# A change to a kernel

A Trainium2 kernel in raw Bass. Each change is traced through the code before it is run; then its result is given, and at the end why.

## The inputs

From the reference program:

~~~python
D_MODEL = 1024
BATCH = 1
SEQ = 256
DEPTH = 2
DEC_BATCH = 8
DEC_SEQ = 4
PAST_LEN = 1024
PAGE_SIZE = 128
N_EVEN = (DEPTH + 1) // 2
N_ODD = DEPTH // 2
HD_A = 64
D_A = D_MODEL // 2
H_A = D_A // HD_A
MOBA_BLOCK = 256
MOBA_TOPK = 3
Q_CHUNK = 16
N_BUCKETS = 32
MAX_DISTANCE = 128
C_CONV = D_MODEL // 2
CONV_W = 31
D_IN_EVEN = 3 * D_A + 2 * C_CONV
D_MIX_EVEN = D_A + C_CONV
D_GM = D_MODEL
GM_CHUNK = 128
G_C = 8
CG = D_GM // G_C
N_MEM = 256
H_X = 4
HD_X = D_MODEL // H_X
N_EXPERTS = 16
N_GROUPS = 4
EPG = N_EXPERTS // N_GROUPS
TOP_K = 2
D_FF = 512
ALPHA = (2 * DEPTH) ** 0.25
BETA = (8 * DEPTH) ** -0.25
LN_EPS = 1e-5
kernel_name = 'hybrid_moba_conv_gmlp_moe_decoder_step'
~~~

The reference program's inputs, by name, type and shape:

~~~text
x_prompt: float32 [1, 256, 1024]
x_sample: float32 [8, 4, 1024]
cache_k: float32 [1, 80, 128, 8, 64]
cache_v: float32 [1, 80, 128, 8, 64]
state_conv: float32 [1, 8, 30, 512]
cache_mem_k: float32 [2, 8, 256, 4, 256]
cache_mem_v: float32 [2, 8, 256, 4, 256]
page_table: int32 [8, 8]
mem_prompt: float32 [1, 256, 1024]
rel_bias: float32 [32, 8]
w_in_even: float32 [1, 1024, 2560]
conv_w: float32 [1, 31, 512]
conv_b: float32 [1, 512]
conv_ln_g: float32 [1, 512]
conv_ln_b: float32 [1, 512]
w_out_even: float32 [1, 1024, 1024]
w_in_odd: float32 [1, 1024, 2048]
sgu_ln_g: float32 [1, 1024]
sgu_ln_b: float32 [1, 1024]
sgu_w: float32 [1, 8, 128, 128]
sgu_b: float32 [1, 8, 128]
w_out_odd: float32 [1, 1024, 1024]
w_xq: float32 [2, 1024, 1024]
w_xkv: float32 [2, 1024, 2048]
w_xo: float32 [2, 1024, 1024]
w_router: float32 [1024, 16]
router_bias: float32 [16]
w_exp_gate: float32 [2, 16, 1024, 512]
w_exp_up: float32 [2, 16, 1024, 512]
w_exp_down: float32 [2, 16, 512, 1024]
ln_g: float32 [2, 3, 1024]
ln_b: float32 [2, 3, 1024]
~~~

## The kernel

This version passes the check below. Parts that the changes do not touch are left out, as marked.

~~~python
from contextlib import ExitStack
import numpy as np
import concourse.bass as bass
from concourse import mybir
ALU = mybir.AluOpType
ACT = mybir.ActivationFunctionType
X = mybir.AxisListType.X
F32 = mybir.dt.float32
I32 = mybir.dt.int32
BF16 = mybir.dt.bfloat16
P = 128
D = 1024
SEQ = 256
DB, DS = 8, 4
NTOK = SEQ + DB * DS
S0 = SEQ
DEPTH = 2
PAST, PAGE = 1024, 128
NPAGE = PAST // PAGE
# ... lines 20 to 22 left out
NB_BUCKET, MAXDIST = 32, 128
NMEM, HX, HDX = 256, 4, 256
NE, NG, EPG, DFF = 16, 4, 4, 512
FT = D // P
ALPHA = (2 * DEPTH) ** 0.25
# ... lines 28 to 30 left out
SLOTS = 6
KSTEPS, XSTEPS = 16, 8
PROMPT_SCORES_AFTER, PROMPT_VALUES_AFTER, MEMORY_VALUES_AFTER = 1, 10, 5
# ... lines 34 to 45 stand in the diff
def bucket(n):
    n = np.maximum(n, 0)
    half = NB_BUCKET // 2
# ... lines 49 to 52 left out
def shape_constants():
    c = np.zeros((P, NCONST), np.float32)
    c[:, C_ID:C_ID + P] = np.eye(P)
    row = np.arange(P)
# ... lines 57 to 68 left out
    c[32:, C_ONCE + 32:C_ONCE + 48] = 0
    c[:, C_LIMIT:C_LIMIT + NFURTHER] = CAP * np.arange(1, NFURTHER + 1) + 0.5
    c[:, C_PLACE:C_PLACE + NE] = CAP * np.arange(NE)
# ... lines 72 to 77 stand in the diff
        t[32 * j + bucket(n)[n >= 0], T_OH4 + np.arange(380)[n >= 0]] = 1
        k = np.arange(PAST)
# ... lines 80 to 84 left out
def unit_order():
# ... lines 86 to 89 left out
    for l in range(DEPTH):
# ... lines 91 to 96 left out
        u += [("memK", l, g, h) for g in range(2) for h in range(2)]
        u += [("memV", l, g, t) for g in range(2) for t in range(2)]
# ... lines 99 to 105 stand in the diff
def tile_order():
    t = []
    def add(stage, n, owners):
        t.extend((stage, i, owners[i % len(owners)]) for i in range(n))
# ... lines 110 to 150 left out
    for l in range(DEPTH):
# ... lines 152 to 190 left out
        if l + 1 < DEPTH:
            t.append((f"mk{l + 1}", 0, "s"))
        add(f"router{l}", 1, "s")
        add(f"xtok{l}", 6, "s")
# ... lines 195 to 201 stand in the diff
    return t
# ... lines 203 to 205 left out
def build(nc, x_prompt, x_sample, cache_k, cache_v, state_conv, cache_mem_k, cache_mem_v, page_table,
# ... lines 207 to 212 left out
    UIDX = {u: i for i, u in enumerate(units)}
# ... lines 214 to 222 left out
    with ExitStack() as ctx:
        def sb(name, shape, dt=F32):
            return ctx.enter_context(nc.sbuf_tensor(name, shape, dt))
# ... lines 226 to 235 stand in the diff
        parT = sb("parT", [P, FT, 14])
        cparT = sb("cparT", [P, 4, 34])
        wrt = sb("wrt", [P, FT, NE])
# ... lines 239 to 244 left out
        psS = ctx.enter_context(nc.psum_tensor("psS", [P, 2, 512], F32))
        psN = ctx.enter_context(nc.psum_tensor("psN", [P, 512], F32))
        psV = ctx.enter_context(nc.psum_tensor("psV", [P, 512], F32))
        def view(off, *shape):
            n = int(np.prod(shape))
            v = arena[:, off:off + n]
            if len(shape) == 2:
                return v.rearrange("p (a b) -> p a b", b=shape[1])
# ... lines 253 to 260 stand in the diff
        prow = view(1536, 1024)
# ... lines 262 to 267 left out
        xtok = view(7168, 3, 1024)
# ... lines 269 to 273 left out
        kT = view(12472, 4, NTOK)
        vtok = view(13624, 3, 512)
# ... lines 276 to 282 stand in the diff
        tab16 = rs[:, 0:190].bitcast(BF16)
# ... lines 284 to 295 left out
        XPT = view(10240, 2, 512)
# ... lines 297 to 306 stand in the diff
        PICK = view(11664, 3, NE)
        MORE = view(11712, NE)
        BASE = view(11728, NE)
        SCAN = view(11744, NE)
        ROW = view(11760, 2, 3)
        WT = view(11766, 2, 3)
        IDX = arena[:, 11772:11778].bitcast(I32).rearrange("p (a b) -> p a b", b=3)
# ... lines 314 to 316 left out
        STEPI, LASTI = arena[:, 11812:11844].bitcast(I32), arena[:, 11844:11845].bitcast(I32)
        STATS = view(11848, 3, 2, 6)
        MV = view(11884, 3, 2)
        VE, SD, RS, NM = (view(11890 + 3 * i, 3) for i in range(4))
        ones = view(11904, P)
# ... lines 322 to 332 stand in the diff
        vT = view(0, 8, NTOK)
# ... lines 334 to 338 left out
        rows_of = [P, P, DB * DS]
        def dram(name, *shape):
            return nc.dram_tensor(name, shape, F32, kind="Internal").ap()
        by_slot = dram("by_slot", NROW, D)
        unit_in = [sem(f"unit_in{i}") for i in range(SLOTS)]
        values_used = sem("values_used")
        acc_full = sem("acc_full")
# ... lines 346 to 363 left out
        scores_read = sem("scores_read")
# ... lines 365 to 383 left out
        mem_in = [sem(f"mem_in{l}") for l in range(DEPTH)]
        qx_ready = sem("qx_ready")
# ... lines 386 to 401 stand in the diff
        norm_ready = sem("token_norm_ready")
# ... lines 403 to 406 left out
        y_left = sem("y_left")
# ... lines 408 to 413 stand in the diff
                self.h = sem(f"{tag}_h")
                self.turned = sem(f"{tag}_h_turned")
                self.ht = sem(f"{tag}_ht")
                self.down = sem(f"{tag}_down")
# ... lines 418 to 425 stand in the diff
        out_even = sem("out_even")
        out_mem = sem("out_mem")
        out_rest = sem("out_rest")
# ... lines 429 to 431 left out
        def slot_rows(c):
            return bass.ds(nc.s_assert_within(CAP * c, 0, NROW - CAP,
                                              skip_runtime_bounds_check_because="there are at most NCHUNK chunks"), CAP)
        def ACC(stage, i):
            return acc[:, TIDX[stage, i] % NACC, :]
        def full(eng, stage, i):
            eng.wait_ge(acc_full, FILLED[TIDX[stage, i] + 1])
# ... lines 439 to 441 left out
        def bank_free(pe, stage, i):
            n = TIDX[stage, i] - NACC
            while n >= 0 and OWNER[n] == "-":
                n -= NACC
            if n >= 0:
                pe.wait_ge(*emptied_by(n))
        def evacuated(eng, stage, i):
            eng.wait_ge(*emptied_by(TIDX[stage, i]))
# ... lines 450 to 452 left out
        def owned(who, stage, n):
# ... lines 454 to 466 stand in the diff
            return 8 * turn_of(nth)
# ... lines 468 to 484 left out
        def slot_free(sp, u):
            if u < SLOTS:
# ... lines 487 to 493 stand in the diff
                full(sp, *READER[k])
        block = ctx.enter_context(nc.Block())
        @block.sync
        def _(sp):
            sp.dma_start(xtok[:, 0:2, :], x_prompt[0].rearrange("(t p) d -> p t d", p=P)).then_inc(in_x, 16)
            sp.dma_start(xtok[0:32, 2, :], x_sample.rearrange("b s d -> (b s) d")).then_inc(in_x, 16)
            sp.dma_start(pages[:, :], page_table.rearrange("(a b) n -> a (b n)", a=1)).then_inc(in_pages, 16)
            def mat(w, n):
                return w[:, 512 * n:512 * n + 512].rearrange("(k p) n -> p k n", p=P)
            def load(u, dst8):
                kind = units[u]
                s = unit_in[u % SLOTS]
                if kind[0] in "KV":
                    cache = cache_k if kind[0] == "K" else cache_v
                    _, g, c = kind
                    for b4 in range(4):
                        for t in range(2):
                            at = (4 * g + b4) * NPAGE + 2 * c + t
                            page = sp.value_load(pages[0:1, at:at + 1], min_val=0, max_val=NPHYS - 1)
                            sp.dma_start(dst8[:, 2 * b4 + t, :],
                                         cache[0, bass.ds(page, 1)].rearrange("a t h d -> (a t) (h d)")).then_inc(s, 16)
                    return
                if kind[0] == "memK":
                    _, l, g, h = kind
                    d4 = slot(u).rearrange("p (b t n) -> p b t n", b=4, t=2)
                    for b4 in range(4):
                        rows = cache_mem_k[l, 4 * g + b4].rearrange("(t p) h d -> p t (h d)", p=P)
                        sp.dma_start(d4[:, b4], rows[:, :, 512 * h:512 * h + 512]).then_inc(s, 16)
                    return
                if kind[0] == "memV":
                    _, l, g, t = kind
                    d4 = slot(u).rearrange("p (b n) -> p b n", b=4)
                    for b4 in range(4):
                        rows = cache_mem_v[l, 4 * g + b4].rearrange("(t p) h d -> p t (h d)", p=P)
                        sp.dma_start(d4[:, b4], rows[:, t, :]).then_inc(s, 16)
# ... lines 529 to 533 left out
                else:
                    _, l, n = kind
                    src = mat({"out": (w_out_even, w_out_odd)[l][0], "xkv": w_xkv[l], "xq": w_xq[l],
                               "xo": w_xo[l]}[kind[0]], n)
                sp.dma_start(dst8, src).then_inc(s, 16)
            u = 0
            while u < len(units):
                if units[u] == ("K", 0, 0):
                    sp.wait_ge(in_pages, 16)
                if u == UIDX["V", 0, 0] + SLOTS:
                    sp.wait_ge(kt_read, KSTEPS)
                    sp.dma_start(memtok[0], mem_prompt[0].rearrange("(t p) d -> p t d", p=P)).then_inc(mem_in[0], 16)
                if units[u][0] != "moe":
                    slot_free(sp, u)
                    load(u, slot(u).rearrange("p (k n) -> p k n", k=8))
# ... lines 549 to 578 stand in the diff
                return pe.matmul(out, lhsT, rhs, start=first, stop=last)
            def project(stage, u, rhs, j0, ready=None, cols=NTOK, order=tuple(range(8))):
                W = slot(u).rearrange("p (k n) -> p k n", k=8)
                arrived(pe, u)
                for j in range(4):
# ... lines 584 to 589 left out
                    last.then_inc(acc_full, 1)
            def mean_tile(stage, zz, w1, n, ready):
# ... lines 592 to 595 left out
                last.then_inc(acc_full, 1)
            pe.wait_ge(in_const, 16)
            pe.wait_ge(in_x, 32)
            for i in range(8):
# ... lines 600 to 603 left out
                last.then_inc(acc_full, 1)
# ... lines 605 to 609 left out
            W = slot(2).rearrange("p (k n) -> p k n", k=8)
# ... lines 611 to 806 left out
            def cross(l):
# ... lines 808 to 905 left out
                for i in range(4):
# ... lines 907 to 912 left out
                    last.then_inc(acc_full, 1)
                if l + 1 < DEPTH:
                    memory_turned(l + 1)
# ... lines 916 to 941 stand in the diff
                bank_free(pe, f"router{l}", 0)
                for t, r in enumerate(rows_of):
# ... lines 944 to 948 left out
                last.then_inc(acc_full, 1)
                for i in range(6):
                    t, half = i // 2, i % 2
# ... lines 952 to 955 left out
                    last.then_inc(acc_full, 1)
# ... lines 957 to 960 left out
                for t in (3, 0, 1, 2):
                    for s_ in range(min(t + 1, 3)):
                        last = mm(R[:, NE * t:NE * t + NE], cst[:, C_BEFORE:C_BEFORE + P] if s_ == t else ones,
                                  MASK[:, s_, :], s_ == 0, s_ == min(t, 2))
# ... lines 965 to 1020 stand in the diff
                        bank_free(pe, f"xf{l}", f)
                        for t, r in enumerate(rows_of):
# ... lines 1023 to 1025 left out
                        last.then_inc(acc_full, 1)
            for l in range(DEPTH):
                if l:
# ... lines 1029 to 1033 left out
                    mean_tile("vvar", mixT, ones_d[:, :], 8, lambda k: pe.wait_ge(sq_v, k // 2 + 1))
                    pe.wait_ge(w_masked, 1)
                    for i in range(2):
# ... lines 1037 to 1039 left out
                        last.then_inc(acc_full, 1)
# ... lines 1041 to 1045 left out
                    last.then_inc(acc_full, 1)
                    for i in range(6):
                        t, half = i // 2, i % 2
# ... lines 1049 to 1080 left out
        def evac(eng, who, stage, n, body):
            for i in owned(who, stage, n):
                full(eng, stage, i)
                body(i, ACC(stage, i)).then_inc(emptied[who], 1)
# ... lines 1085 to 1092 left out
        def common(eng, who):
            copy, scale = copier(eng, who), scaler(eng, who)
            def rows(i):
                return P if i < 2 else 32
            def xkt(l, i):
                for n in (4 * i + 1, 4 * i + 3):
                    if OWNER[TIDX[f"xkt{l}", n]] != who:
# ... lines 1100 to 1106 stand in the diff
            def kt(i, between=lambda n: None):
                for n in (4 * i + 1, 4 * i + 3):
                    full(eng, "kt", n)
                    if i >= 2:
                        eng.wait_ge(kt_read, i - 1)
                    copy(KT[:, i % 2, n % 4 - 1:n % 4 + 1, :], two_banks("kt", n)).then_inc(emptied[who], 1)
                    between(n)
            def cnew_left(l):
                eng.wait_ge(out_rest, 16 * (5, 6)[l])
            return dict(
# ... lines 1117 to 1130 left out
                mk=lambda l: evac(eng, who, f"mk{l}", 4, lambda i, a: copy(
# ... lines 1132 to 1135 left out
                mktok=lambda l: cnew_left(l) or evac(eng, who, f"mktok{l}", 4, lambda i, a: copy(
                    mktok[l][:, i // 2, 512 * (i % 2):512 * (i % 2) + 512], a)),
                xq=lambda l: evac(eng, who, f"xq{l}", 8, lambda i, a: scale(qT[:, i, :], a[:, 0:NTOK], HDX ** -0.5)),
# ... lines 1139 to 1147 stand in the diff
        def sample_rows(eng, who, g):
            copy = copier(eng, who)
            full(eng, f"pvt{g}", 0)
# ... lines 1151 to 1157 left out
            ins.then_inc(emptied[who], 1)
        def ptpo(eng, who, table, l=None):
            copy = copier(eng, who)
# ... lines 1161 to 1180 left out
        def _(dve):
            steps = [0]
            def link(ins):
                steps[0] += 1
                ins.then_inc(dve_step, 1)
                dve.wait_ge(dve_step, steps[0])
# ... lines 1187 to 1338 left out
            for l in range(DEPTH):
# ... lines 1340 to 1401 left out
                def mem_rows(g):
                    dve.wait_ge(values_used, 8 + 4 * l + 2 * g + 2)
                    dve.tensor_copy(XPV[:, 1, :], psN[:, :]).then_inc(xpv_ready, 1)
# ... lines 1405 to 1424 left out
                if l + 1 < DEPTH:
                    cm["memT"](l + 1)
# ... lines 1427 to 1432 stand in the diff
                sc, sel, cmp_ = RT[:, 48:96], RT[:, 96:144], RT[:, 144:336]
# ... lines 1434 to 1473 left out
                dve.tensor_tensor(POS, R[:, 0:48].rearrange("p (t e) -> p t e", t=3),
                                  BASE.unsqueeze(1).to_broadcast([P, 3, NE]), ALU.add).then_inc(emptied["v"], 1)
                evacuated(dve, f"rank{l}", 0)
                link(dve.tensor_tensor(POS, POS, MASK, ALU.mult))
# ... lines 1478 to 1492 stand in the diff
                link(dve.reciprocal(mx, mx))
                link(dve.tensor_tensor(COMB, tmp.rearrange("p (t e) -> p t e", t=3),
                                       mx.unsqueeze(2).to_broadcast([P, 3, NE]), ALU.mult))
                for pick in range(2):
# ... lines 1497 to 1528 stand in the diff
                    dve.wait_ge(gathered[t], 32 * (l + 1))
                    link(dve.scalar_tensor_tensor(out=YA[0:r, t, :], in0=YA[0:r, t, :], scalar=WT[0:r, 0, t:t + 1],
                                                  in1=XTOK[0:r, t, :], op0=ALU.mult, op1=ALU.add))
# ... lines 1532 to 1563 left out
        def _(act):
# ... lines 1565 to 1652 left out
            def norm_rows(l, t):
                r = rows_of[t]
                act.wait_ge(norm_ready, 3 * l + t + 1)
                act.activation(YA[0:r, t, :], YA[0:r, t, :], ACT.Identity, bias=NM[0:r, t:t + 1],
                               scale=RS[0:r, t:t + 1]).then_inc(normed, 1)
            for l in range(DEPTH):
# ... lines 1659 to 1697 left out
                def mem_rows(g):
                    act.wait_ge(values_used, 8 + 4 * l + 2 * g + 2)
                    act.activation(XPV[:, 0, :], psV[:, :], ACT.Copy).then_inc(xpv_ready, 1)
# ... lines 1701 to 1717 left out
                    .then_inc(emptied["s"], 1)
# ... lines 1719 to 1742 stand in the diff
                    act.wait_ge(var_ready, 3 * l + t + 1)
# ... lines 1744 to 1751 left out
                if l + 1 < DEPTH:
                    evac(act, "s", f"xf{l}", 8, lambda f, a: act.activation(
                        xT[:, f, :], a[:, 0:NTOK], ACT.Identity, bias=parT[:, f, 3 * l + 8:3 * l + 9],
                        scale=parT[:, f, 3 * l + 2:3 * l + 3]))
        @block.gpsimd
        def _(pool):
# ... lines 1758 to 1767 left out
            pool.dma_start(rbias[:, :], router_bias.rearrange("(a e) -> a e", a=1).to_broadcast([P, NE])).then_inc(in_misc, 16)
# ... lines 1769 to 1787 left out
            pool.dma_start(new_conv_prompt[0, 0], cnew[0:30, 0, :]).then_inc(out_rest, 16)
            pool.dma_start(new_conv_sample[0, :, 26:30, :], cnew[0:32, 1, :]).then_inc(out_rest, 16)
# ... lines 1790 to 1806 left out
            for l in range(DEPTH):
                if l:
                    evacuated(pool, "vtok", 4), evacuated(pool, "vtok", 5)
# ... lines 1810 to 1848 stand in the diff
                    for pick, to in ((0, YA), (1, YB)):
                        pool.indirect_dma_start(to[0:r, t, :], None, by_slot,
                                                bass.IndirectOffsetOnAxis(IDX[0:r, pick, t:t + 1], 0)).then_inc(gathered[t], 16)
                if l == 0:
# ... lines 1853 to 1860 left out
                    pool.tensor_copy(W4R, W4.unsqueeze(2).to_broadcast([DS, 8, DB, DS])).then_inc(w_masked, 1)
# ... lines 1862 to 1872 left out
            pool.dma_start(y_prompt[0].rearrange("(t p) d -> p t d", p=P), YA[:, 0:2, :]).then_inc(out_rest, 16)
# ... lines 1874 to 1884 left out
def kernel(**inputs):
# ... lines 1886 to 1892 left out
    for name in _INS + list(consts):
        a = _np.ascontiguousarray(inputs[name] if name in inputs else consts[name])
        arrays[f"in_{name}"] = a
        args.append(nc.dram_tensor(f"in_{name}", a.shape, _mybir.dt.from_np(a.dtype), kind="ExternalInput").ap())
    for i, shape in enumerate(_OUTS):
        args.append(nc.dram_tensor(f"out_{i}", shape, _mybir.dt.float32, kind="ExternalOutput").ap())
# ... lines 1899 to 1901 left out
~~~

## The check

Each version is built for the chip and then run in the instruction-level simulator with its race detector on. The run must end, and the outputs must be finite and agree with the reference within bounds. A version can fail by a data race, a semaphore race, a deadlock, NaN or inf, wrong values, a read of memory that it has not written, or a refusal by the build. The simulator fills memory that was never written with NaN and refuses most reads of bytes that still belong to an earlier tile.

## Change 1, to the kernel above

~~~diff
--- before.py
+++ after.py
@@ -34,12 +34,12 @@
 UNIT = 8 * 512
 NACC = 4
 C_ID, C_OWN, C_IDX, C_FIRST, C_TRI = 0, 128, 192, 196, 200
-C_BEFORE, C_ONCE, C_LIMIT, C_PLACE, C_BLOCK, C_REP = 216, 344, 392, 400, 416, 448
-NCONST = 480
+C_BEFORE, C_ONCE, C_LIMIT, C_PLACE, C_BLOCK, C_REP, C_ROW = 216, 344, 392, 400, 416, 448, 480
+NCONST = 512
 CAP = 32
 NCHUNK = NE + (2 * NTOK - NE) // CAP
 NROW = CAP * NCHUNK
-NXT = -(-NROW // P)
+SETS = 3
 NFURTHER = -(-NTOK // CAP) - 1
 T_OH4, T_OHS = 0, 380
 NTABLE = 380 + PAST + DB * DS
@@ -72,6 +72,7 @@
     r = np.arange(32)
     c[:32, C_BLOCK:C_BLOCK + 32] = (r[:, None] // 4 == r[None, :] // 4) & (r[:, None] <= r[None, :])
     c[:4, C_REP:C_REP + 32] = np.tile(np.eye(4), 8)
+    c[:, C_ROW:C_ROW + CAP] = np.arange(CAP)
     t = np.zeros((P, NTABLE), np.float32)
     for j in range(4):
         n = np.arange(380) - 252 + 128 - j
@@ -99,7 +100,7 @@
         u += [("xo", l, n) for n in range(2)]
         if l + 1 < DEPTH:
             u += [("xkv", l + 1, n) for n in range(2)]
-        u += [("moe", l, n) for n in range(3 * NE)]
+        u += [("moe", l, n) for n in range(SLOTS)]
         if l + 1 < DEPTH:
             u += [("xkv", l + 1, n) for n in range(2, 4)]
     return u
@@ -195,7 +196,6 @@
         add(f"rank{l}", 1, "v")
         if l + 1 < DEPTH:
             t += [(f"mk{l + 1}", n, "s") for n in (1, 2, 3)]
-        add(f"xg{l}", 2 * NXT, "vs")
         if l + 1 < DEPTH:
             add(f"mv{l + 1}", 4, "s")
             add(f"xf{l}", 8, "vs")
@@ -226,10 +226,8 @@
         def sem(name):
             return ctx.enter_context(nc.semaphore(name))
         ring = sb("ring", [P, SLOTS, UNIT])
-        xT = sb("xT", [P, FT, NTOK])
-        zT = sb("zT", [P, FT, NTOK])
-        mixT = sb("mixT", [P, FT, NTOK])
-        qT = sb("qT", [P, FT, NTOK])
+        feats = sb("feats", [P, 4 * FT * NTOK])
+        xT, zT, mixT, qT = (feats[:, FT * NTOK * i:FT * NTOK * (i + 1)].rearrange("p (f m) -> p f m", f=FT) for i in range(4))
         arena = sb("arena", [P, 17408])
         cst = sb("cst", [P, NCONST])
         ones_d = sb("ones_d", [P, P])
@@ -253,8 +251,6 @@
             if len(shape) == 3:
                 return v.rearrange("p (a b c) -> p a b c", b=shape[1], c=shape[2])
             return v
-        def flat(t, a, b):
-            return t.rearrange("p f m -> p (f m)")[:, 0:a * b].rearrange("p (a b) -> p a b", b=b)
         ident = cst[:, C_ID:C_ID + P]
         KT = view(0, 8, 512).rearrange("p (s b) m -> p s b m", s=2)
         tab = view(0, NTABLE)
@@ -276,7 +272,6 @@
         SBIAS = view(15160, 1024)
         OBIAS = view(16184, 2, 32)
         PTP = view(16248, 2, 384)
-        NOUGHT = SBIAS
         RB4 = view(17016, 32)
         SBL = view(17048, 128)
         ucmp = std[:, 0:128].rearrange("p (f m) -> p f m", f=4)
@@ -297,10 +292,9 @@
         QX = [arena[:, a:a + 2048].rearrange("p (b f m) -> p b f m", f=8, m=32) for a in (11264, 4096)]
         MKT = [[view(13312, 4, 512), view(15360, 4, 512)], [view(2048, 4, 512), view(15104, 4, 512)]]
         memtok = [view(2048, 2, 1024), view(8448, 2, 1024)]
-        XE = view(0, FT, NROW)
+        EXTRA = [arena[:, 0:UNIT], arena[:, UNIT:2 * UNIT], feats[:, 2 * FT * NTOK:2 * FT * NTOK + UNIT]]
         YA, YB = view(0, 3, 1024), view(3072, 3, 1024)
         XTOK = view(8448, 3, 1024)
-        XROWS = [flat(b, 2, 1024) for b in (zT, mixT, qT)]
         POS = view(11520, 3, NE)
         COMB = view(11568, 3, NE)
         MASK = view(11616, 3, NE)
@@ -322,11 +316,14 @@
         OVER = view(12032, NE, NFURTHER)
         RT = arena[:, 12128:12128 + 672]
         work = zT.rearrange("p f m -> p (f m)")
-        XS = work[:, 0:256].rearrange("p (f m) -> p f m", m=CAP)
-        SG = work[:, 256:512]
-        H = work[:, 512:768]
-        HT = work[:, 768:896].rearrange("p (j m) -> p j m", j=2)
-        YS = work[0:CAP, 896:1920]
+        XS = work[:, 0:256].rearrange("p (j m) -> p j m", j=2)
+        XR = work[:, 256:512]
+        SG = work[:, 512:768]
+        H = work[:, 768:1024]
+        HT = work[:, 1024:1152].rearrange("p (j m) -> p j m", j=2)
+        YS = work[:, 1152:1664]
+        PT, EQA, EQB = (work[:, 1664 + 96 * i:1760 + 96 * i].rearrange("p (t m) -> p t m", m=CAP) for i in range(3))
+        LEFT = work[:, 1952:1958].rearrange("p (a b) -> p a b", b=3)
         W4 = arena[0:DS, 10496:10528].rearrange("p (g t) -> p g t", g=8)
         W4R = arena[0:DS, 10528:10784].rearrange("p (g b t) -> p g b t", g=8, b=DB)
         GAMMA, BETA = view(12800, 1024), view(13824, 1024)
@@ -386,16 +383,11 @@
         comb_ready = sem("comb_ready")
         ranks_ready = sem("ranks_ready")
         scores_set = sem("router_scores_set")
-        slots_ready = sem("slots_ready")
-        scattered = sem("scattered")
-        nought = sem("nought_set")
-        slots_zero = sem("slots_zero")
-        rows_in = [sem(f"rows_in{i}") for i in range(3)]
+        extra_in = [sem(f"extra_in{i}") for i in range(3)]
         ones_ready = sem("rank_ones_ready")
         steps_ready = sem("steps_ready")
         x_scaled = sem("x_scaled")
-        gate_up_used = sem("gate_up_used")
-        down_used = sem("down_used")
+        expert_used = sem("expert_used")
         gathered = [sem(f"gathered{t}") for t in range(3)]
         var_ready = sem("token_var_ready")
         sd_ready = sem("token_sd_ready")
@@ -408,6 +400,11 @@
         y_right = sem("y_right")
         class Chunks:
             def __init__(self, tag):
+                self.table = sem(f"{tag}_table")
+                self.compared = sem(f"{tag}_compared")
+                self.picked = sem(f"{tag}_picked")
+                self.rows_out = sem(f"{tag}_rows_out")
+                self.rows_turned = sem(f"{tag}_rows_turned")
                 self.rows = sem(f"{tag}_x_rows")
                 self.gate_up = sem(f"{tag}_gate_up")
                 self.silu = sem(f"{tag}_silu")
@@ -418,8 +415,6 @@
                 self.y = sem(f"{tag}_y")
                 self.stored = sem(f"{tag}_y_stored")
         chunks = [Chunks(f"chunk{l}") for l in range(DEPTH)]
-        def matrix_done(sp, j, n):
-            sp.wait_ge((gate_up_used, gate_up_used, down_used)[j], n)
         g_in = sem("gmlp_in")
         w_masked = sem("w_masked")
         mixed = sem("mixed")
@@ -454,13 +449,19 @@
             return [i for i in range(n) if OWNER[TIDX[stage, i]] == who]
         def slot(u):
             return ring[:, u % SLOTS, :]
-        LANDED = []
+        def experts_in(j):
+            return -(-(NE - j // 3) // SETS)
+        LANDED, BEFORE = [], []
         total = [0] * SLOTS
         for n, k in enumerate(units):
-            total[n % SLOTS] += 16 * (8 if k[0] in "KV" else 4 if k[0][:3] == "mem" else 1)
+            BEFORE.append(total[n % SLOTS])
+            total[n % SLOTS] += 16 * (8 if k[0] in "KV" else 4 if k[0][:3] == "mem" else experts_in(k[2]) if k[0] == "moe" else 1)
             LANDED.append(total[n % SLOTS])
-        def arrived(eng, u, more=0):
-            eng.wait_ge(unit_in[u % SLOTS], LANDED[u] + more)
+        def arrived(eng, u):
+            eng.wait_ge(unit_in[u % SLOTS], LANDED[u])
+        def place(l, p, j):
+            u = UIDX["moe", l, 3 * p + j] if p < 2 else None
+            return (slot(u), unit_in[u % SLOTS], BEFORE[u]) if p < 2 else (EXTRA[j], extra_in[j], 16 * experts_in(6) * l)
         def turn_of(nth):
             return 2 * (nth // 3) + nth % 3
         def xr(nth):
@@ -487,7 +488,8 @@
                 return
             k = units[u - SLOTS]
             if k[0] == "moe":
-                matrix_done(sp, k[2] % 3, NE * k[1] + k[2] // 3 + 1)
+                p = k[2] // 3
+                sp.wait_ge(expert_used, NE * k[1] + p + 1 + SETS * (experts_in(3 * p) - 1))
             elif k[0] in ("V", "memV"):
                 sp.wait_ge(values_used, 4 * k[1] + k[2] + 1 if k[0] == "V" else 8 + 4 * k[1] + 2 * k[2] + k[3] + 1)
             else:
@@ -549,30 +551,26 @@
                     u += 1
                     continue
                 l = units[u][1]
-                def expert_pair(i, first):
-                    for j in range(6):
-                        if first:
-                            slot_free(sp, u + j)
-                        else:
-                            matrix_done(sp, j % 3, NE * l + j // 3 - 1 + 2 * i)
-                        e = 2 * i + j // 3
-                        w = (w_exp_gate, w_exp_up, w_exp_down)[j % 3]
-                        k = 8 if j % 3 < 2 else 4
-                        sp.dma_start(slot(u + j).rearrange("p (k n) -> p k n", k=k),
-                                     w[l, bass.ds(e, 1)].rearrange("a (k p) n -> p (a k) n", p=P))\
-                          .then_inc(unit_in[(u + j) % SLOTS], 16)
-                expert_pair(0, True)
-                sp.wait_ge(scattered, 16 * 6 * (l + 1))
-                for n in range(3):
-                    sp.dma_start(XROWS[n], by_slot[256 * n:256 * n + 256].rearrange("(t p) d -> p t d", p=P))\
-                      .then_inc(rows_in[n], 16)
-                full(sp, f"xg{l}", 3)
-                sp.dma_start(XROWS[0], by_slot[768:1024].rearrange("(t p) d -> p t d", p=P)).then_inc(rows_in[0], 16)
-                full(sp, f"xg{l}", 5)
-                sp.dma_start(XROWS[1][0:NROW - 1024, 0, :], by_slot[1024:NROW]).then_inc(rows_in[1], 16)
-                with sp.Fori(1, NE // 2) as i:
-                    expert_pair(i, False)
-                u += 3 * NE
+                def expert(e, p, n):
+                    for j in range(3):
+                        where, landed, _ = place(l, p, j)
+                        w = (w_exp_gate, w_exp_up, w_exp_down)[j]
+                        sp.dma_start(where.rearrange("p (k n) -> p k n", k=(8, 8, 4)[j]),
+                                     w[l, bass.ds(e, 1)].rearrange("a (k p) n -> p (a k) n", p=P)).then_inc(landed, 16)
+                for p in range(2):
+                    for j in range(3):
+                        slot_free(sp, u + 3 * p + j)
+                    expert(p, p, 0)
+                full(sp, f"var{3 * l + 1}", 0)
+                sp.wait_ge(out_mem, 32 * (l + 1))
+                expert(2, 2, 0)
+                with sp.Fori(1, NE // SETS) as n:
+                    for p in range(SETS):
+                        sp.wait_ge(expert_used, NE * l + 1 + p + SETS * (n - 1))
+                        expert(SETS * n + p, p, n)
+                sp.wait_ge(expert_used, NE * l + NE - SETS)
+                expert(NE - 1, 0, NE // SETS)
+                u += SLOTS
         @block.tensor
         def _(pe):
             def mm(out, lhsT, rhs, first, last):
@@ -916,26 +914,37 @@
                 mean_tile(f"var{nth}", mixT, ones_d[:, :], 8, lambda k: pe.wait_ge(squared, 4 * turn_of(nth) + k // 2 + 1))
                 if l + 1 < DEPTH:
                     memory_keys(l + 1, (0,))
+            def pick(S, c):
+                pe.wait_ge(S.table, c + 1)
+                for t in range(3):
+                    for q in range(4):
+                        last = mm(psN[32 * q:32 * q + 32, 0:256], PT[:, t, :], XTOK[:, t, 256 * q:256 * q + 256], t == 0, t == 2)
+                last.then_inc(S.picked, 1)
+            def turn_picked(S, c):
+                pe.wait_ge(S.rows_out, c + 1)
+                for j in range(2):
+                    last = pe.transpose(psN[:, P * j:P * j + P], XR[:, P * j:P * j + P], ident)
+                last.then_inc(S.rows_turned, 1)
             def gate_and_up(S, c, Wg, Wu):
                 pe.wait_ge(S.rows, c + 1)
                 for k in range(8):
                     for q in range(4):
-                        last = mm(psS[32 * q:32 * q + 32, 0, 0:256], XS[:, k, :],
+                        last = mm(psS[32 * q:32 * q + 32, 0, 0:256], XS[:, k % 2, 32 * (k // 2):32 * (k // 2) + 32],
                                   (Wg, Wu)[q // 2][:, k, 256 * (q % 2):256 * (q % 2) + 256], k == 0, k == 7)
                 last.then_inc(S.gate_up, 1)
             def turn_h(S, c):
                 pe.wait_ge(S.h, c + 1)
+                pe.wait_ge(S.y, c + 1)
                 for j in range(2):
-                    last = pe.transpose(psN[:, P * j:P * j + P], H[:, P * j:P * j + P], ident)
+                    last = pe.transpose(psV[:, P * j:P * j + P], H[:, P * j:P * j + P], ident)
                 last.then_inc(S.turned, 1)
             def down(S, c, Wd):
-                pe.wait_ge(S.y, c + 1)
                 pe.wait_ge(S.ht, c + 1)
                 for k in range(4):
                     for q in range(4):
                         last = mm(psV[32 * q:32 * q + 32, 0:256], HT[:, k % 2, 32 * (k // 2):32 * (k // 2) + 32],
                                   Wd[:, k, 256 * q:256 * q + 256], k == 0, k == 3)
-                return last.then_inc(S.down, 1)
+                last.then_inc(S.down, 1)
             def mark(signal):
                 mm(acc[0:32, 3, 511:512], ident[:, 0:32], ident[:, 0:1], True, True).then_inc(signal, 1)
             def experts(l):
@@ -965,56 +974,35 @@
                 last.then_inc(acc_full, 1)
                 if l + 1 < DEPTH:
                     memory_keys(l + 1, (1, 2, 3))
-                for i in range(2 * NXT):
-                    t, half = i // 2, i % 2
-                    r = min(P, NROW - P * t)
-                    if half == 0 and t % 2 == 0:
-                        pe.wait_ge(rows_in[t // 2 % 3], 16 * (1 + t // 6 + (2 * l if t // 2 % 3 < 2 else l)))
-                    bank_free(pe, f"xg{l}", i)
-                    for f in range(4):
-                        at = 512 * half + P * f
-                        last = pe.transpose(ACC(f"xg{l}", i)[:, P * f:P * f + r], XROWS[t // 2 % 3][0:r, t % 2, at:at + P],
-                                            ident[0:r, 0:r])
-                    last.then_inc(acc_full, 1)
-                for i in range(2 * NXT):
-                    evacuated(pe, f"xg{l}", i)
+                S = chunks[l]
+                pick(S, 0)
+                turn_picked(S, 0)
+                def expert(e, p, n):
+                    W = []
+                    for j in range(3):
+                        where, landed, before = place(l, p, j)
+                        W.append(where.rearrange("p (k n) -> p k n", k=(8, 8, 4)[j]))
+                        pe.wait_ge(landed, before + 16 + 16 * n)
+                    extra = pe.value_load(STEPI[0:1, bass.ds(2 * e, 1)], min_val=0, max_val=NFURTHER)
+                    first = pe.value_load(STEPI[0:1, bass.ds(2 * e + 1, 1)], min_val=0, max_val=NCHUNK - 1)
+                    with pe.Fori(0, extra + 1) as j:
+                        c = first + j
+                        gate_and_up(S, c, W[0], W[1])
+                        pick(S, c + 1)
+                        turn_h(S, c)
+                        turn_picked(S, c + 1)
+                        down(S, c, W[2])
+                    mark(expert_used)
                 pe.wait_ge(steps_ready, l + 1)
-                S = chunks[l]
-                u0 = UIDX["moe", l, 0]
-                def matrices(e):
-                    return [slot(u0 + 3 * (e % 2) + j).rearrange("p (k n) -> p k n", k=(8, 8, 4)[j]) for j in range(3)]
-                def expert_in(e, j, pairs_on):
-                    arrived(pe, u0 + 3 * (e % 2) + j, 16 * pairs_on)
-                def expert(e, n, i, into):
-                    Wg, Wu, Wd = matrices(e)
-                    extra = pe.value_load(STEPI[0:1, bass.ds(2 * n, 1)], min_val=0, max_val=NFURTHER)
-                    first = pe.value_load(STEPI[0:1, bass.ds(2 * n + 1, 1)], min_val=0, max_val=NCHUNK - 1)
-                    expert_in(e, 2, i)
-                    with pe.If(extra > 0):
-                        with pe.Fori(0, extra) as j:
-                            c = first + j
-                            gate_and_up(S, c + 1, Wg, Wu)
-                            down(S, c, Wd)
-                            turn_h(S, c + 1)
-                    c = first + extra
-                    mark(gate_up_used)
-                    if into is not None:
-                        Ng, Nu, _ = matrices(e + 1)
-                        expert_in(e + 1, 0, into), expert_in(e + 1, 1, into)
-                        gate_and_up(S, c + 1, Ng, Nu)
-                    down(S, c, Wd)
-                    mark(down_used)
-                    if into is not None:
-                        turn_h(S, c + 1)
-                Wg, Wu, _ = matrices(0)
-                expert_in(0, 0, 0), expert_in(0, 1, 0)
-                gate_and_up(S, 0, Wg, Wu)
-                turn_h(S, 0)
-                with pe.Fori(0, NE // 2 - 1) as i:
-                    expert(0, 2 * i, i, i)
-                    expert(1, 2 * i + 1, i, i + 1)
-                expert(0, NE - 2, NE // 2 - 1, NE // 2 - 1)
-                expert(1, NE - 1, NE // 2 - 1, None)
+                for i in range(3 if l + 1 < DEPTH else 0):
+                    evacuated(pe, f"mk{l + 1}", i + 1)
+                for i in range(6):
+                    evacuated(pe, f"xtok{l}", i)
+                evacuated(pe, f"rank{l}", 0)
+                with pe.Fori(0, NE // SETS) as n:
+                    for p in range(SETS):
+                        expert(SETS * n + p, p, n)
+                expert(NE - 1, 0, NE // SETS)
                 if l + 1 < DEPTH:
                     memory_values(l + 1)
                     for f in range(8):
@@ -1100,7 +1088,8 @@
                         continue
                     full(eng, f"xkt{l}", n)
                     if l == 0 and i == 0:
-                        eng.wait_ge(slots_zero, 16 * NXT)
+                        eng.wait_ge(scores_read, 2)
+                        eng.wait_ge(out_rest, 16 * 5)
                     if 8 * l + i >= 2:
                         eng.wait_ge(xk_read, 8 * l + max(i - 1, 0))
                     copy(MKT[l][i % 2][:, n % 4 - 1:n % 4 + 1, :], two_banks(f"xkt{l}", n)).then_inc(emptied[who], 1)
@@ -1139,9 +1128,6 @@
                 xkt=xkt,
                 xtok=lambda l: evac(eng, who, f"xtok{l}", 6, lambda i, a: copy(
                     XTOK[0:rows_of[i // 2], i // 2, 512 * (i % 2):512 * (i % 2) + 512], a[0:rows_of[i // 2], :])),
-                xg=lambda l: evac(eng, who, f"xg{l}", 2 * NXT, lambda i, a: copy(
-                    XE[:, 4 * (i % 2):4 * (i % 2) + 4, P * (i // 2):min(P * (i // 2) + P, NROW)],
-                    a.rearrange("p (f m) -> p f m", f=4)[:, :, 0:min(P, NROW - P * (i // 2))])),
                 vtok=lambda: evac(eng, who, "vtok", 6, lambda i, a: copy(
                     gvtok[0:rows(i // 2), i // 2, 512 * (i % 2):512 * (i % 2) + 512], a[0:rows(i // 2), :])),
             )
@@ -1427,6 +1413,8 @@
                 normalise(3 * l + 1)
                 dve.memset(RT[:, 48:96], 1.0).then_inc(scores_set, 1)
                 dve.memset(ones, 1.0).then_inc(ones_ready, 1)
+                dve.memset(XTOK[32:64, 2, :], 0.0)
+                dve.memset(XTOK[64:128, 2, :], 0.0)
                 dve.memset(MV, 0.0).then_inc(chunks[l].y, 1)
                 evacuated(dve, f"router{l}", 0)
                 dve.wait_ge(in_misc, 16)
@@ -1478,15 +1466,27 @@
                 dve.tensor_reduce(ROW[:, 0, :], POS, X, ALU.max)
                 link(dve.tensor_reduce(ROW[:, 1, :], POS, X, ALU.add))
                 link(dve.tensor_tensor(ROW[:, 1, :], ROW[:, 1, :], ROW[:, 0, :], ALU.subtract))
-                dve.tensor_copy(IDX, ROW).then_inc(slots_ready, 1)
+                S = chunks[l]
+                row = cst[:, C_ROW:C_ROW + CAP].unsqueeze(1).to_broadcast([P, 3, CAP])
+                def table(c):
+                    dve.wait_ge(S.table, c)
+                    compare(c)
+                def compare(c):
+                    dve.tensor_tensor(EQA, LEFT[:, 0, :].unsqueeze(2).to_broadcast([P, 3, CAP]), row, ALU.is_equal)
+                    dve.tensor_tensor(EQB, LEFT[:, 1, :].unsqueeze(2).to_broadcast([P, 3, CAP]), row, ALU.is_equal)                       .then_inc(S.compared, 1)
+                    dve.wait_ge(S.compared, c + 1)
+                    dve.tensor_tensor(PT, EQA, EQB, ALU.add)
+                    dve.tensor_scalar(LEFT, LEFT, -float(CAP), None, ALU.add).then_inc(S.table, 1)
+                link(dve.tensor_copy(LEFT, ROW))
+                compare(0)
                 link(dve.tensor_copy(STEPS.rearrange("p (e j) -> p e j", j=2)[:, :, 0], MORE))
                 link(dve.tensor_scalar(STEPS.rearrange("p (e j) -> p e j", j=2)[:, :, 1], BASE, 1.0 / CAP, None, ALU.mult))
                 link(dve.tensor_tensor(LASTF, MORE[:, NE - 1:NE], STEPS[:, 2 * NE - 1:2 * NE], ALU.add))
+                dve.tensor_copy(IDX, ROW)
                 dve.tensor_copy(STEPI, STEPS)
                 dve.tensor_copy(LASTI, LASTF).then_inc(steps_ready, 1)
-                dve.wait_ge(out_mem, 32 * (l + 1))
-                cm["xg"](l)
-                full(dve, f"xg{l}", 2 * NXT - 1)
+                dve.wait_ge(S.picked, 1)
+                table(1)
                 dve.memset(H[0:64, :], 0.0)
                 link(dve.tensor_tensor(tmp, sc, top, ALU.mult))
                 link(dve.tensor_reduce(mx, tmp.rearrange("p (t e) -> p t e", t=3), X, ALU.add))
@@ -1497,32 +1497,24 @@
                     link(dve.tensor_tensor(PICK, POS, ROW[:, pick, :].unsqueeze(2).to_broadcast([P, 3, NE]), ALU.is_equal))
                     link(dve.tensor_tensor(PICK, PICK, COMB, ALU.mult))
                     link(dve.tensor_reduce(WT[:, pick, :], PICK, X, ALU.add))
-                S = chunks[l]
-                def hidden(c):
+                def chunk(c):
                     dve.wait_ge(S.silu, c + 1)
                     dve.tensor_tensor(H[64:128, :], SG[64:128, :], psS[64:128, 0, 0:256], ALU.mult).then_inc(S.h, 1)
-                def hidden_turned(c):
                     dve.wait_ge(S.turned, c + 1)
-                    dve.tensor_copy(HT, psN[:, 0:256].rearrange("p (j m) -> p j m", j=2)[:, :, 64:128]).then_inc(S.ht, 1)
-                def rows_out(c):
+                    dve.tensor_copy(HT, psV[:, 0:256].rearrange("p (j m) -> p j m", j=2)[:, :, 64:128]).then_inc(S.ht, 1)
+                    table(c + 2)
+                def rows_left(c, to):
                     dve.wait_ge(S.down, c + 1)
-                    for q in range(4):
-                        last = dve.tensor_copy(YS[:, 256 * q:256 * q + 256], psV[32 * q:32 * q + 32, 0:256])
-                    last.then_inc(S.y, 1)
+                    dve.tensor_copy(to, psV[:, 0:256]).then_inc(S.y, 1)
                 dve.wait_ge(steps_ready, l + 1)
                 last = dve.value_load(LASTI[0:1, 0:1], min_val=NE - 1, max_val=NCHUNK - 1)
-                hidden(0)
-                hidden_turned(0)
-                hidden(1)
-                rows_out(0)
-                hidden_turned(1)
-                with dve.Fori(1, last) as c:
-                    hidden(c + 1)
-                    dve.wait_ge(S.stored, 16 * c)
-                    rows_out(c)
-                    hidden_turned(c + 1)
-                dve.wait_ge(S.stored, 16 * last)
-                rows_out(last)
+                for c in range(2):
+                    chunk(c)
+                    rows_left(c, YS[:, 256 * c:256 * c + 256])
+                with dve.Fori(2, last + 1) as c:
+                    chunk(c)
+                    dve.wait_ge(S.stored, 64 * (c - 1))
+                    rows_left(c, YS[:, bass.ds((c & 1) * 256, 256)])
                 dve.wait_ge(x_scaled, l + 1)
                 def z_rows(t):
                     r = rows_of[t]
@@ -1719,24 +1711,21 @@
                 cm["xtok"](l)
                 if l + 1 < DEPTH:
                     memory_keys(l + 1, (1, 2, 3))
-                act.wait_ge(out_mem, 32 * (l + 1))
-                cm["xg"](l)
                 S = chunks[l]
-                def take(c, at):
-                    act.activation(XS, XE[:, :, at], ACT.Copy).then_inc(S.rows, 1)
-                def silu(c):
+                def rows_in_order(c):
+                    act.wait_ge(S.picked, c + 1)
+                    act.activation(XR, psN[:, 0:256], ACT.Copy).then_inc(S.rows_out, 1)
+                    act.wait_ge(S.rows_turned, c + 1)
+                    act.activation(XS, psN[:, 0:256].rearrange("p (j m) -> p j m", j=2), ACT.Copy).then_inc(S.rows, 1)
+                rows_in_order(0)
+                act.wait_ge(steps_ready, l + 1)
+                last = act.value_load(LASTI[0:1, 0:1], min_val=NE - 1, max_val=NCHUNK - 1)
+                with act.Fori(0, last + 1) as c:
                     act.wait_ge(S.gate_up, c + 1)
                     act.activation(SG[64:128, :], psS[0:64, 0, 0:256], ACT.Silu).then_inc(S.silu, 1)
-                for i in range(2 * NXT):
-                    evacuated(act, f"xg{l}", i)
-                act.wait_ge(steps_ready, l + 1)
-                last = act.value_load(LASTI[0:1, 0:1], min_val=NE - 1, max_val=NCHUNK - 1)
-                take(0, slice(0, CAP))
-                silu(0)
-                with act.Fori(0, last) as c:
-                    take(c + 1, slot_rows(c + 1))
-                    act.wait_ge(S.h, c + 1)
-                    silu(c + 1)
+                    rows_in_order(c + 1)
+                act.activation(XTOK[:, 0:2, :], XTOK[:, 0:2, :], ACT.Copy, scale=ALPHA)
+                act.activation(XTOK[0:32, 2, :], XTOK[0:32, 2, :], ACT.Copy, scale=ALPHA).then_inc(x_scaled, 1)
                 if l + 1 < DEPTH:
                     memory_values(l + 1, (0, 1))
                 for t, r in enumerate(rows_of):
@@ -1810,39 +1799,24 @@
                     pool.dma_start(new_gmlp_v[0].rearrange("b s d -> (b s) d"), gvtok[0:32, 2, :]).then_inc(out_rest, 16)
                 if l == 0:
                     last_channels()
-                    pool.wait_ge(scores_read, 2)
-                    pool.memset(NOUGHT, 0.0).then_inc(nought, 1)
-                    pool.wait_ge(nought, 1)
-                    for n in range(NXT):
-                        r = min(P, NROW - P * n)
-                        pool.dma_start(by_slot[P * n:P * n + r], NOUGHT[0:r]).then_inc(slots_zero, 16)
                     full(pool, "xpo0", 3)
                     pool.dma_start(memtok[1], mem_prompt[0].rearrange("(t p) d -> p t d", p=P)).then_inc(mem_in[1], 16)
                 for i in range(4):
                     evacuated(pool, f"mv{l}", i), evacuated(pool, f"mktok{l}", i)
                 pool.dma_start(new_mem_v[l, 0].rearrange("(t p) h d -> p t (h d)", p=P), mvtok[l]).then_inc(out_mem, 16)
                 pool.dma_start(new_mem_k[l, 0].rearrange("(t p) h d -> p t (h d)", p=P), mktok[l]).then_inc(out_mem, 16)
-                for i in range(6):
-                    evacuated(pool, f"xtok{l}", i)
-                pool.wait_ge(slots_zero, 16 * NXT)
-                pool.wait_ge(slots_ready, l + 1)
-                for t, r in enumerate(rows_of):
-                    for pick in range(2):
-                        pool.indirect_dma_start(by_slot, bass.IndirectOffsetOnAxis(IDX[0:r, pick, t:t + 1], 0),
-                                                XTOK[0:r, t, :], None).then_inc(scattered, 16)
                 if l + 1 == DEPTH:
                     pool.dma_start(GAMMA, ln_g[l, 2:3].to_broadcast([P, D])).then_inc(ln_rows, 16)
                     pool.dma_start(BETA, ln_b[l, 2:3].to_broadcast([P, D])).then_inc(ln_rows, 16)
-                pool.wait_ge(scattered, 16 * 6 * (l + 1))
-                pool.tensor_scalar(XTOK[:, 0:2, :], XTOK[:, 0:2, :], ALPHA, None, ALU.mult)
-                pool.tensor_scalar(XTOK[0:32, 2, :], XTOK[0:32, 2, :], ALPHA, None, ALU.mult).then_inc(x_scaled, 1)
                 S = chunks[l]
                 pool.wait_ge(steps_ready, l + 1)
                 last = pool.value_load(LASTI[0:1, 0:1], min_val=NE - 1, max_val=NCHUNK - 1)
                 with pool.Fori(0, last + 1) as c:
                     pool.wait_ge(S.y, c + 2)
-                    pool.dma_start(by_slot[slot_rows(c)], YS).then_inc(S.stored, 16)
-                pool.wait_ge(S.stored, 16 * last + 16)
+                    for q in range(4):
+                        pool.dma_start(by_slot[slot_rows(c), 256 * q:256 * q + 256],
+                                       YS[32 * q:32 * q + 32, bass.ds((c & 1) * 256, 256)]).then_inc(S.stored, 16)
+                pool.wait_ge(S.stored, 64 * last + 64)
                 pool.tensor_tensor(SPARE, LASTF[0:1], LASTF[0:1], ALU.add).then_inc(all_stored, 1)
                 pool.wait_ge(all_stored, l + 1)
                 for t, r in enumerate(rows_of):
~~~

### Trace

**1. Hunks in order.**
- Constants: `C_ROW` 480..511, `NCONST` 512, `SETS` 3; `NXT` goes.
- Units: 6 "moe" units per layer instead of 48. Tiles: the 18 `xg` tiles leave.
- Memory: `feats` holds xT, zT, mixT, qT. `EXTRA` is arena 0..8191 plus feats 4608..8703. The zT work area gets XS, XR, SG, H, HT, YS, PT, EQA, EQB, LEFT.
- Semaphores: `expert_used`, `extra_in`, and table/compared/picked/rows_out/rows_turned per layer; the slot zeroing and scatter semaphores go.
- SP: three weight sets in rotation. PE: `pick` builds chunk rows by matmul into psN; `turn_h` moves to psV.
- `xkt`: waits on `scores_read` and `out_rest`.
- DVE: zeroes XTOK rows 32..127 of t=2, builds PT, copies `psV[:, 0:256]` into a half of YS.
- ACT: XR, XS, Silu, and XTOK scaling. Pool: no zeroing or scatter; four stores per chunk.

**2. Sizes.** FT*NTOK = 2304. The work area ends at 1664+288+6 = 1958 < 2304, so it stays in zT. `EXTRA[2]` ends at 8704 < 9216 and starts at 4608, where mixT starts. XTOK starts at arena 8448, above 8192. NCHUNK = 16+560//32 = 33 and NROW = 1056, unchanged.

**3. Do the weight counts match?** `experts_in` gives 6 for j=0..2, 5 for 3..5 and 5 for the extra set. Experts 0,1,2 load first, the loop n=1..4 loads 3..14, then 15 goes to set 0. Before expert 3, SP waits for `expert_used` 1; before 14, for 3+9 = 12; before 15, for 13. Each names the previous user of the set (experts 0, 11, 12). The PE wait is `before + 16 + 16 * n`, with one load of a given matrix in flight per semaphore. `slot_free` after the layer gives 16 for p=0 and 14 for p=1, the last experts 15 and 13. The counts hold.

**4. Bank shift.** Eighteen tiles removed shifts later tiles by two of four banks; the pairs taken by `two_banks` keep their parity. `mark` writes bank 3, and the PE first waits for mk, xtok and rank to be evacuated. The router's bank is reused by xtok 3. Closed.

**5. The removed `slots_zero` wait.** It ordered MKT against SBIAS and the stores from `vtok`. The new waits are `scores_read` 2 and `out_rest` 80. The `mktok` evacuation already waits for 80 at l=0. Padding rows now come from zero columns of PT. t=2 rows above 32 meet XTOK rows that DVE memset, before `S.table` is incremented. Gathers read only rows of stored chunks.

**6. Chunk pipeline.** `compare(0)` raises table to 1. DVE waits for picked 1, then `table(1)` raises it to 2. In chunk 0, PE does gate_up(0), pick(1), turn_h(0), turn_picked(1), down(0). DVE rewrites PT in `table(2)` only after `turned` 1, issued after pick(1); matmuls complete in order. The next write of psN follows `S.rows`, incremented by ACT's read of psN. psV: turn_h waits for `S.y` c+1, whose first increment is the MV memset. At c = last, pick(last+1) uses the PT made in chunk(last-1), and ACT consumes it. No circular wait appears.

**7. First `pick` and XTOK.** pick(S,0) waits only `pe.wait_ge(S.table, c + 1)`, yet ACT writes XTOK in the `xtok` evacuation. Is there another ordering? Let router be tile r; xtok is r+1..r+6, rank r+7. At l=0, mk1..3 are r+8..r+10, and their bank frees cover r+4..r+6, all of XTOK. At l=1 there is no mk. Rank's bank free covers r+3, which is xtok 2 only. xtok 3, 4, 5 hold the second half of t=1 and all of t=2. The printed `evacuated(pe, f"xtok{l}", i)` lines come after `pick(S, 0)`. The removed pool code had waited for all six before reading XTOK. The printed chain through DVE to `S.table` shows no wait on these ACT copies. Lines 957 to 960 and 1434 to 1473 are left out, so an unseen wait cannot be excluded; on the printed lines this is a possible data race in layer 1.

**8. The two YS halves.** Pool, for each c, waits `S.y` c+2 and issues four stores, each `.then_inc(S.stored, 16)`: 64 per chunk. Nothing in that loop waits for the stores of chunk c-1. DVE, from c=2, does `dve.wait_ge(S.stored, 64 * (c - 1))` and then overwrites half `c & 1`, used by chunk c-2.

At c=2: the target is 64, meant for chunk 0's four stores. DVE has already done rows_left(1), so `S.y` is 3 and pool may have issued chunk 1's four stores, also adding to `S.stored`. Up to 128 can arrive, and 64 can be reached with, say, 48 from chunk 0 and 16 from chunk 1. At a middle trip c=5 the target is 256, with chunk 4's 64 concurrent in the same way. At c=last it repeats.

Does the queue order save it? The Trainium skill's DMA page says two DMAs in flight on one semaphore let the later one's early engine completions fill the count, and asks for one semaphore per in-flight slot. It also says nothing orders DMAs across the 16 engines. Between rows_left(1) and the wait at c=2, chunk(2) waits for silu and turned, none of which depends on a store. So no line closes it.

The version before waited `16 * c` before rows_out(c), the full total of all stores then issued, so its count had one meaning. The new count is one chunk short of the issued total. The final `64 * last + 64` is a full total and sound.

**9. Remaining places.** The YS DMA slices start at partitions 0, 32, 64, 96, and each destination is 32 by 256. XTOK scaling on ACT follows `picked` last+2, so PE has finished reading XTOK. YA gathers follow the final stored wait, which follows the last down, so `EXTRA[0]` is no longer read. These close.

**10. Weighing.** Two faults stand. The `S.stored` wait is met in layer 0 at the third chunk, and there are at least 16 chunks, so it is reached in every run. The XTOK ordering gap comes only in layer 1 and rests partly on unseen lines. The expected first report is a semaphore race on `S.stored`; a data race on YS or XTOK is the next likeliest.

Verdict before the run: it fails with a semaphore race (chance of passing: 14 in 100).

### Result

The version failed with a semaphore race.

~~~text
SemaphoreRace: DVE (I-7718) waits for semaphore $185 chunk0_y_stored >= 64, which can be met by Pool (I-9290) (incremented it to 16), Pool (I-9301) (incremented it to 32), Pool (I-9312) (incremented it to 48), Pool (I-9323) (incremented it to 64) and also by Pool (I-9290) (incremented it to 80), Pool (I-9301) (incremented it to 96), Pool (I-9312) (incremented it to 112), Pool (I-9323) (incremented it to 128): on hardware the wait may pass after either.
~~~

## Trying a fix

Step 8 found this fault. `chunk0_y_stored` is `S.stored` of layer 0; DVE's `>= 64` is `64 * (c - 1)` at c = 2. The four Pool stores raise it to 16..64 for chunk 0 and 80..128 for chunk 1, unordered. Step 7's `XTOK` gap is mended too.

~~~diff
--- before.py
+++ after.py
@@ -975,4 +975,6 @@
                 if l + 1 < DEPTH:
                     memory_keys(l + 1, (1, 2, 3))
+                for i in range(6):
+                    evacuated(pe, f"xtok{l}", i)
                 S = chunks[l]
                 pick(S, 0)
@@ -997,6 +999,4 @@
                 for i in range(3 if l + 1 < DEPTH else 0):
                     evacuated(pe, f"mk{l + 1}", i + 1)
-                for i in range(6):
-                    evacuated(pe, f"xtok{l}", i)
                 evacuated(pe, f"rank{l}", 0)
                 with pe.Fori(0, NE // SETS) as n:
@@ -1814,4 +1814,5 @@
                 with pool.Fori(0, last + 1) as c:
                     pool.wait_ge(S.y, c + 2)
+                    pool.wait_ge(S.stored, 64 * c)
                     for q in range(4):
                         pool.dma_start(by_slot[slot_rows(c), 256 * q:256 * q + 256],
~~~

Pool now issues chunk c's stores only after all `64 * c` earlier increments. Those of chunk c-1 therefore come after the ones that DVE's `64 * (c - 1)` counts, while DVE may still fill the other half of `YS`. At c = 0 the new wait is for 0. The moved `xtok` waits cannot close a circle, since ACT makes those copies before `rows_in_order(0)`. A further race that the first report hid, in the reused arena or `feats`, is the main risk. Chance of passing: 72 in 100.

The patched version passed the check.

The run confirms that the semaphore race is gone and that no other fault shows in the check; it was not run on a chip. The patch cures the fault. It gives up the overlap between the stores of successive chunks, while DVE may still fill the other half of `YS`. The moved `xtok` waits were not tested alone: the gap that they close in layer 1 rests partly on left-out lines and is not proven.

## Why change 1 failed

For a wait for at least a count, an increment that it does not count, if as large as those that it counts, is safe only when ordered after the wait or after the increments that it counts. The DMA page of the Trainium skill gives the hardware reason: completions of a later DMA can fill an earlier one's count. Before the change, DVE waited for the full total issued, `16 * c`, so no uncounted store was in flight.

A chip could be harmed: nothing orders the 16 engines, so DVE could overwrite the half of `YS` that chunk 0's stores still read. That corruption was not run.

The trace in hindsight. Step 8 decided it, and it holds: no line made Pool wait for the stores of chunk c-1 before it issued those of chunk c. Its c=5 case, recounted, holds too: target 256, issued total up to 320.

Step 7 rested partly on left-out lines. The first version stopped at `S.stored`, and the patched version already had the `xtok` waits before `pick(S, 0)`, so neither run shows whether layer 1 had a race there.

Step 5 closed the removal of the `by_slot` zeroing. The first result did not test that; the patched version passed without the zeroing, which agrees with the step.

To carry over. When a wait is relaxed to a count below the total that may be issued before it passes, as when one buffer becomes two halves, look at each increment that the target does not count. It is safe when it is ordered after the wait, or after the increments that the wait counts; ordered after neither, one as large as those can meet the wait in their place. In the patched version the issued total may still exceed DVE's target, and that is safe, because the newer chunk's stores are issued only after the counted ones have completed.
